# A change to a kernel

A Trainium2 kernel in raw Bass. Each change is traced through the code before it is run; then its result is given, and at the end why.

## The inputs

From the reference program:

~~~python
D_MODEL = 1024
BATCH = 1
SEQ = 1024
DEPTH = 1
DEC_BATCH = 8
DEC_SEQ = 1
PAST_LEN = 4096
PAGE_SIZE = 128
N_GROUPS = 4
W_GRP = D_MODEL // N_GROUPS
HEAD_DIM = 64
H_A = W_GRP // HEAD_DIM
H_C = W_GRP // HEAD_DIM
H_M = 4
HEAD_DIM_M = W_GRP // H_M
G_B = 4
GB_DIM = W_GRP // G_B
CHUNK = 128
QBLK = 128
C_PAIRS = ((128, 1), (512, 4), (2048, 16))
C_WIN = 2048
N_MEM = 256
N_BUCKETS = 32
MAX_DIST = 2048
CONV_W = 3
D_FF = ((8 * D_MODEL // 3 + 127) // 128) * 128
FORGET_BIAS_MEAN = 2.0
EPS = 1e-6
NEG = -1e30
PROJ_WIDTHS = (W_GRP, W_GRP, W_GRP, H_A, W_GRP, W_GRP, W_GRP, W_GRP, W_GRP, W_GRP)
D_IN = sum(PROJ_WIDTHS)
kernel_name = 'hybrid_fox_sgu_dilated_mem_decoder_step'
_drawn_inputs = setup_inputs
def setup_inputs(seed: int = 0) -> dict:
    key = jax.random.key(seed)
    ks = iter(jax.random.split(key, 40))
    def nrm(shape, scale=1.0):
        return scale * jax.random.normal(next(ks), shape, jnp.float32)
    n_pages = PAST_LEN // PAGE_SIZE
    n_used = DEC_BATCH * n_pages
    n_pool = n_used + (n_used + 3) // 4
    cw = min(C_WIN, PAST_LEN)
    page_table = jax.random.permutation(next(ks), n_pool)[:n_used].reshape(DEC_BATCH, n_pages).astype(jnp.int32)
    return {
        'x_prompt': nrm((BATCH, SEQ, D_MODEL)),
        'x_sample': nrm((DEC_BATCH, DEC_SEQ, D_MODEL)),
        'mem_prompt': nrm((BATCH, N_MEM, D_MODEL)),
        'cache_a_k': nrm((DEPTH, n_pool, PAGE_SIZE, H_A, HEAD_DIM)),
        'cache_a_v': nrm((DEPTH, n_pool, PAGE_SIZE, H_A, HEAD_DIM)),
        'cache_a_logf': jax.nn.log_sigmoid(FORGET_BIAS_MEAN + nrm((DEPTH, n_pool, PAGE_SIZE, H_A))),
        'cache_c_k': nrm((DEPTH, DEC_BATCH, cw, H_C, HEAD_DIM)),
        'cache_c_v': nrm((DEPTH, DEC_BATCH, cw, H_C, HEAD_DIM)),
        'cache_mem_k': nrm((DEPTH, DEC_BATCH, N_MEM, H_M, HEAD_DIM_M)),
        'cache_mem_v': nrm((DEPTH, DEC_BATCH, N_MEM, H_M, HEAD_DIM_M)),
        'state_ffn_conv': nrm((DEPTH, DEC_BATCH, CONV_W - 1, 2 * D_FF)),
        'page_table': page_table,
        'norm_mix': 1.0 + nrm((DEPTH, D_MODEL), 0.02),
        'w_in': nrm((DEPTH, D_MODEL, D_IN), D_MODEL ** -0.5),
        'b_forget': FORGET_BIAS_MEAN + nrm((DEPTH, H_A), 0.5),
        'qk_gain': 1.0 + nrm((DEPTH, 6, HEAD_DIM), 0.02),
        'w_spatial': nrm((DEPTH, G_B, CHUNK, CHUNK), CHUNK ** -0.5),
        'b_spatial': 1.0 + nrm((DEPTH, G_B, CHUNK), 0.1),
        'rel_bias': nrm((N_BUCKETS, H_C), 0.1),
        'norm_mem': 1.0 + nrm((DEPTH, D_MODEL), 0.02),
        'w_mem_kv': nrm((DEPTH, D_MODEL, 2 * W_GRP), D_MODEL ** -0.5),
        'norm_out': 1.0 + nrm((DEPTH, D_MODEL), 0.02),
        'w_out': nrm((DEPTH, D_MODEL, D_MODEL), D_MODEL ** -0.5),
        'norm_ffn': 1.0 + nrm((DEPTH, D_MODEL), 0.02),
        'w_up': nrm((DEPTH, D_MODEL, 2 * D_FF), D_MODEL ** -0.5),
        'conv_w': nrm((DEPTH, CONV_W, 2 * D_FF), CONV_W ** -0.5),
        'conv_b': nrm((DEPTH, 2 * D_FF), 0.02),
        'w_down': nrm((DEPTH, D_FF, D_MODEL), D_FF ** -0.5),
    }
def setup_inputs(seed=0):
    import zlib
    import numpy as np
    out = dict(_drawn_inputs(seed))
    spreads = {}
    factors = {'norm_mix': 2.825,
     'norm_mem': 2.837,
     'norm_out': 3.573,
     'norm_ffn': 2.936,
     'conv_b': 5.106}
    for name, (base, spread) in spreads.items():
        noise = np.random.default_rng([zlib.crc32(name.encode()), seed]).standard_normal(out[name].shape)
        drawn = base * np.exp(spread * noise) if base else spread * noise
        out[name] = jnp.asarray(drawn.astype(out[name].dtype))
    for name, factor in factors.items():
        out[name] = (out[name] * factor).astype(out[name].dtype)
    return out
~~~

## The kernel

This version passes the check below. Parts that the changes do not touch are left out, as marked.

~~~python
import math
import numpy as np
import concourse.bass as bass
from concourse import mybir
from concourse.alu_op_type import AluOpType as ALU
from contextlib import ExitStack
P = 128
DM, SEQ, NSAMP, NMEM = 1024, 1024, 8, 256
COLS = NSAMP + SEQ
KC = DM // P
NT = SEQ // P
WG, HD, NH = 256, 64, 4
DFF = 2816
FT = DFF // P
# ... lines 15 to 23 left out
NSET = 12
# ... lines 25 to 61 left out
for _n, _w in (("id", P), ("one", P), ("u", P), ("lm", 3), ("dm", 32), ("e8", 32), ("rs", 32)):
# ... lines 63 to 72 left out
def build(nc, t):
# ... lines 74 to 78 left out
    with ctx:
# ... lines 80 to 82 left out
        def at(name, shape, dt=f32, off=None):
            size = int(np.prod(shape[1:])) * 4
            size = (size + 31) // 32 * 32
            o = cur[0] if off is None else off
            if off is None:
                cur[0] += size
            assert o + size <= end, (name, o + size - end)
            return nc.alloc_sbuf_tensor_at(name, list(shape), dt, offset=o), o + size
# ... lines 91 to 113 left out
        row2 = [hoff + 8 * COLS * i for i in range(7)]
        qst = at("qst", [P, 2, NT, P], f32, row2[0])[0]; kst = at("kst", [P, 2, NT, P], f32, row2[1])[0]
        qst0 = at("qst0", [P, NT, P], f32, u10_0)[0]
        kst0 = at("kst0", [P, NT, P], f32, 224416)[0]
        qhl = at("qhl", [P, 2, SEQ], f32r, row2[2])[0]; khh = at("khh", [P, 2, SEQ], f32r, row2[3])[0]
        q1c = at("q1c", [P, 2, SEQ], f32r, row2[4])[0]; klc = at("klc", [HD + 2, 2, SEQ], f32r, row2[5])[0]
        vring, o = at("vring", [P, 4, 4, WG], f32, row2[6])
        CUT = NT - 1
        FREE = CUT * P
        assert o <= cur[0]
        R = cur[0]
        o = R
        NW = 12
        whi, o = at("whi", [P, NW, 512], f32r, o); wlo, o = at("wlo", [P, NW, 512], f32r, o)
        wst, o = at("wst", [P, 4, 512], f32, o)
        zo, o = at("zo", [P, 4, 512], f32, o)
        sq, o = at("sq", [P, 2, 512], f32, o)
        tok1_off = o
        cut_tails = sq[0:HD, 0, WG:2 * WG].rearrange("p (a c) -> p a c", a=2)
        o += 4096
        ob, o = at("ob", [P, 2, WG], f32, o)
        wsT, o = at("wsT", [P, NH, P], f32, o)
        crow, o = at("crow", [4 * NT, 3, P], f32r, o)
        pidx, o = at("pidx", [P, 2], i32, o)
        pidx_end = o
        lft = at("lft", [P, 2, NH, P], f32, u10_0)[0]
        lmask = at("lmask", [P, 2 * NH * P], f32, pidx_end)[0]
        lscan = at("lscan", [P, 2 * NH * P], f32, 224416)[0]
        rtab = at("rtab", [4, NR], f32, 224416)[0]
        relb = at("relb", [32, NH], f32, 224416 + 4608)[0]
        o2 = R
        oN, o2 = at("oN", [P, NT, DM], f32, o2)
        att0 = o2
# ... lines 147 to 153 stand in the diff
        osqj, o2 = at("osqj", [P, WG], f32, o2)
        toe0 = o2
        assert o2 == R + 24576 * 2 + 2 * 2048
        toeA, o2 = at("toeA", [P, SEQ], f32, o2)
        mkd, o2 = at("mkd", [P, NSET, WG], f32, o2)
        lg0 = o2
        lg, o2 = at("lg", [P, 2, SEQ], f32, o2)
        pts, o2 = at("pts", [P, 2, NT, P], f32, o2)
        osq = at("osq", [P, DM], f32, lg0)[0]
        acc8 = at("acc8", [NSAMP, NH, NH, HD], f32, toe0)[0]
        o = max(o, o2)
        zs, o = at("zs", [NSAMP, 2308], f32, o)
        sA, o = at("sA", [P, 8, PAGES, NH], f32, o)
        accx = at("accx", [NSAMP, 2, NH, HD], f32, o - 4096)[0]
        lfp = at("lfp", [P, 2, PSZ * NH], f32, o)[0]
        tok_off = [o - 4096, tok1_off]
        bias0 = o
        biasA, o = at("biasA", [P, 4, 8 * PAGES // 4, NH], f32, o)
        bias_k = at("bias_k", [P, 4, 8 * PAGES // 4, NH], f32, pidx_end)[0]
        oS = at("oS", [NSAMP, 4, WG], f32, bias0)[0]
        tok_off += [o, o + 4096]
        qb, o = at("qb", [P, 8, WG], f32, o)
        tok = [at(f"tok{i}", [P, DM], f32, tok_off[i])[0] for i in range(4)]
        ring, o = at("ring", [P, 4, 4, WG], f32, o)
        x7 = at("x7", [P, 7, 516], f32, o - 16384)[0]
        coh = at("coh", [32, NR + 320], f32, bias0 + 4096 + 1024)[0]
        wost1 = at("wost1", [P, KC, P], f32, o)[0]
        wost0 = at("wost0", [P, KC, P], f32, u10_0)[0]
        prod8 = at("prod8", [NSAMP, 2, WG], f32, u10_0 + 4096)[0]
        HC = 258
        H2 = 2 * HC
        Q = R
        x2off = end - KC * COLS * 4
# ... lines 187 to 209 left out
        upr.append(at("upr1", [P, 7, 512], f32, o6 - 14336)[0])
# ... lines 211 to 224 left out
        HK = FT // 2
# ... lines 226 to 231 left out
        w_a = [at(f"wa{k}", [P, 512], f32, wa_off[k])[0] for k in range(HK)]
        w_b = [at(f"wb{k}", [P, 512], f32, set1 + 2048 * k)[0] for k in range(HK)]
        bh, bl, wh, wl, wr = [], [], [], [], []
        for n, o5 in enumerate((set0, set0 + 8256, set0 + 16512, spare)):
            h_, o6 = at(f"bh{n}", [P, H2], f32r, o5)
            bh.append(h_)
            h_, o6 = at(f"bl{n}", [P, H2], f32r, o6)
            bl.append(h_)
            h_, o6 = at(f"wh{n}", [P, 512], f32r, o6)
            wh.append(h_)
            wr.append(at(f"wr{n}", [P, 512], f32, o6)[0])
            h_, o6 = at(f"wl{n}", [P, 512], f32r, o6)
            wl.append(h_)
# ... lines 245 to 251 left out
        ps = ctx.enter_context(nc.psum_tensor("ps", [P, 8, 512], f32))
# ... lines 253 to 260 left out
        ident, ones, ustr = cv("id"), cv("one"), cv("u")
# ... lines 262 to 276 left out
        def S(name):
            if name not in sems:
                sems[name] = ctx.enter_context(nc.semaphore(name))
            return sems[name]
# ... lines 281 to 325 left out
        def chunk_turns():
            turns = {u: [] for u in range(-1, NU)}
            for b in range(1, 5):
                for kc in range(KC):
                    turns[UI[(b - 1, kc if kc < 4 else 7)]].append(POS[b] * KC + kc)
# ... lines 331 to 342 left out
        for u_ in range(NU):
            acc_ += k_room[u_]
            while n_ < NKP and acc_ * NKP >= (n_ + 1) * sum(k_room.values()) * 0.999:
                K_AT[u_].append(n_)
# ... lines 347 to 381 left out
        HEADS = [(ATT, hh) for hh in range(NH)] + [(MEMG, 0), (MEMG, 2)] + [(DIL, hh) for hh in range(NH)]
        PAIR = [0, 0, 1, 1, 2, 3, 4, 4, 5, 5]
        PAIR_GROUP = [ATT, ATT, MEMG, MEMG, DIL, DIL]
        STEPS = len(HEADS) * NT
        VCOL = [slice(0, HD + 1), slice(HD + 1, 2 * HD + 2)]
        DORD = [4, 5, 6, 7, 0, 1, 2, 3]
        S3_, S1_, S2_, S4_, A11_, A12_, A22_ = range(7)
        PROD = [("P1", 0)]
        for p in range(FT):
            PROD += [("P5", p), ("P6", p), ("P2", p), ("P7", p)] + ([("P1", p + 1)] if p + 1 < FT else []) \
                + [("P4", p), ("P3", p)]
        p_no = {x: n + 1 for n, x in enumerate(PROD)}
        NPROD = len(PROD)
        slotX, slotY, slotW, slotF = [0], [1], [2], [3]
        for p in range(FT):
            slotX.append(slotF[p]); slotY.append(slotW[p]); slotW.append(slotX[p]); slotF.append(slotY[p])
        PHASE = ["P1", "P2", "P6", "P7", "P4", "P5", "P3"]
        NSTEP = len(PHASE) * HK
        def step_of(phase, k):
            return PHASE.index(phase) * HK + k
        def col_half(c):
            return slice(0, H2) if c == 0 else slice(H2, COLS)
        def operand(st):
            ph, k = PHASE[st // HK], st % HK
            f = k if ph in ("P1", "P6", "P7", "P5") else HK + k
            return act_t[f][:, col_half(1 if ph in ("P7", "P3") else 0)]
        def weight(st):
            ph, k = PHASE[st // HK], st % HK
            return (w_a[k] if ph in ("P1", "P7") else w_b[k] if ph in ("P2", "P5") else wr[st % 4])[:, :]
        RING_NO = {}
        for ph_ in ("P1", "P6", "P4", "P3"):
            for k_ in range(HK):
                RING_NO[step_of(ph_, k_)] = len(RING_NO)
# ... lines 415 to 425 stand in the diff
                if k_ == 1:
                    SUM_BETWEEN[step_of(ph_, k_)].append((name_, k_))
                else:
                    SUM_BEHIND[step_of(ph_, k_) - 1].append((name_, k_))
            SUM_BEHIND[step_of("P7", k_)].append(("T4", k_))
            SUM_BETWEEN[step_of("P4", k_)] += [("S1", k_), ("S2b", k_)]
            SUM_BEFORE[step_of("P5", k_) - 2].append(("T1", k_))
        SUM_BEHIND[29].append(("x12", 0))
        SUM_BEHIND[37].append(("x22", 0))
        SUM_BEHIND[40].append(("x21", 0))
        VEC_NO = {}
        EVICT_AT = {step_of(ph_, HK - 1) + 2: ph_ for ph_ in PHASE[1:-1]}
        for st_ in range(NSTEP):
            first_, second_ = (SUM_BETWEEN, SUM_BEFORE) if st_ in EVICT_AT else (SUM_BEFORE, SUM_BETWEEN)
            for x_ in first_[st_] + second_[st_] + SUM_BEHIND[st_]:
                VEC_NO[x_] = 2 * FT + len(VEC_NO) + 1
        MV0, ST0 = 21, 3 * FT
        EVICT = ["P2", "P6", "P7", "P4", "P5", "P3"]
        def xq(mi, ni):
            return scr_x2[4 * mi:4 * mi + 4, :, col_half(ni)].rearrange("d p c -> p d c")
        OUT_AT = {"P2": (xq0, 0, 0), "P6": (xq1, 0, 1), "P7": (xq2, 1, 1), "P4": (xq0, 1, 0), "P5": (xq2, 1, 1), "P3": (xq1, 0, 1)}
        XT = [7, 6, 5, 4, 3, 2, 1, 0, "S"]
        SX = {0: 0, 2: 1, 3: 2, 1: 3}
        qdil = oN[:, :, WG:2 * WG]
        OCOL = {ATT: 0, DIL: WG, MEMG: 3 * WG}
        ALTERNATE = [7, 0, 6, 1, 5, 2, 4, 3]
        ALTERNATE_0 = [6, 0, 7, 1, 5, 2, 4, 3]
        PREP_TWO = {0: "k0", 2: "k1", 4: "q1", 6: "q0"}
        PREP_MEM = {0: "k0", 2: "q0", 6: "q1"}
        def two(H):
            return HEADS[H][0] != MEMG
        def prep_piece(H, s):
            if H + 1 >= len(HEADS):
                return None
            return (PREP_TWO if two(H + 1) else PREP_MEM).get(s)
        def gcol(H, r0):
            return ssx[r0:r0 + HD, 11 + HEADS[H][0]:12 + HEADS[H][0]]
        def nblk(g):
            return qtile(g) + 1 if two(g // NT) else 4
        def qtile(g):
            H, s = divmod(g, NT)
            return s if not two(H) else ALTERNATE_0[s] if H == 0 else ALTERNATE[s] if H + 1 < len(HEADS) else NT - 1 - s
        big_to = [0]
        for g_ in range(STEPS):
            big_to.append(big_to[-1] + (nblk(g_) > 4))
        FIRST = {"k0": 4, "k1": 5, "q1": 6, "q0": 7}
        prep_list = [(H, p) for H in range(len(HEADS)) for p in ((PREP_TWO if two(H) else PREP_MEM).values() if H else FIRST)]
# ... lines 473 to 489 left out
        for k_ in range(32, NVA):
            v_step[k_] = max(v_step[k_], M0 + 6)
        V_AT = {}
        for k_, g_ in enumerate(v_step):
            V_AT.setdefault(g_, []).append(k_)
# ... lines 495 to 502 left out
        H2_ORDER = [f for k_ in range(HK) for f in ((k_, HK + k_) if k_ >= 4 else (HK + k_,))]
# ... lines 504 to 511 left out
        for k_ in range(NV):
            if vset(k_)[2]:
                SET_END[v_step[k_]] = SET_END.get(v_step[k_], []) + [(vset(k_)[0], k_)]
# ... lines 515 to 521 left out
        def _(sp):
# ... lines 523 to 674 left out
            for g in range(STEPS):
# ... lines 676 to 688 left out
                if g == 20:
                    sp.dma_start(oN[:, :, 2 * WG:3 * WG], scr_b.rearrange("(t p) c -> p t c", p=P)).then_inc(S("ob_ld"), 16)
# ... lines 691 to 806 left out
            def wb_load(n):
                if n >= 4:
                    sp.wait_ge(S(f"tok_ld{n % 4}"), wb_total(n - 4))
                if n >= HK:
                    sp.wait_ge(S("st_lo"), ST0 + step_of("P2", n - HK) + 1)
                src = down_w(0, HK + n) if n < HK else down_w(1, n - HK)
                sp.dma_start(w_b[n % HK][:, :], src).then_inc(S(f"tok_ld{n % 4}"), 16)
            def ring_load(st):
                ph, k = PHASE[st // HK], st % HK
# ... lines 816 to 818 left out
                sp.dma_start(wr[st % 4][:, :], down_w(mi, HK + k)).then_inc(S(f"ring_ld{n % 4}"), 16)
# ... lines 820 to 852 left out
            for k in range(8, HK):
# ... lines 854 to 861 left out
            for k in range(HK):
# ... lines 863 to 868 left out
            for st in range(HK, NSTEP):
                ph, k = PHASE[st // HK], st % HK
                if st in RING_NO:
                    ring_load(st)
                if HK < st <= 2 * HK:
# ... lines 874 to 899 left out
            def wait(self, name, c):
                if c > self.cur.get(name, 0):
                    self.cur[name] = c
                    self.eng.wait_ge(S(name), c)
# ... lines 904 to 929 left out
        def _(pe):
# ... lines 931 to 975 left out
            def prep(H, piece):
# ... lines 977 to 986 left out
                nb = 2 if piece == "k0" and not two(H) else 4
# ... lines 988 to 990 left out
            def slot_free(g):
                if g >= 2:
                    T_.wait("s_nm" if two((g - 2) // NT) else "s_exp", g - 1)
            def qk(g):
                H, s = divmod(g, NT)
                W = P * nblk(g)
# ... lines 997 to 1003 left out
                if s == 1 and two(H):
                    T_.wait("p_lo", PN[(H, "q0")])
                if s == 4 and not two(H):
                    T_.wait("p_lo", PN[(H, "q1")])
                if s == 0:
                    T_.wait("p_lo", PN[(H, "q1" if two(H) else "q0")])
# ... lines 1010 to 1020 left out
                if two(H):
                    q0 = qtile(g) * P
                    for c in range(0, W, 512):
                        w = min(512, W - c)
# ... lines 1025 to 1118 left out
            def tp(g):
                nb = nblk(g)
                T_.wait("s_exp", g + 1)
                T_.wait("s_eva", g)
                for j in range(min(nb, 4)):
                    i = pe.transpose(ps[:, 4, j * P:(j + 1) * P], lg[:, g % 2, j * P:(j + 1) * P], ident)
                i.then_inc(S("s_tpa"), 1)
                if nb > 4:
                    T_.wait("s_evb", big_to[g])
                    T_.wait("tail_cp", 2)
                    for j in range(4, nb):
                        i = pe.transpose(ps[:, 5, (j - 4) * P:(j - 3) * P], lg[:, g % 2, j * P:(j + 1) * P], ident)
                    i.then_inc(S("s_tpb"), 1)
            def pv_(g):
# ... lines 1133 to 1138 left out
                T_.wait("s_o", g)
                for j in range(nb):
                    if two(H):
# ... lines 1142 to 1164 left out
            def turn(x):
# ... lines 1166 to 1169 left out
                if x == 2:
                    T_.wait("den_cp", 1)
                    T_.wait("s_o", STEPS)
# ... lines 1173 to 1177 left out
                for j in range(KC):
                    src = oS[:, j // 2, (j % 2) * P:(j % 2 + 1) * P] if tt == "S" else oN[:, tt, j * P:(j + 1) * P]
# ... lines 1180 to 1247 left out
            pe.wait_ge(S("s_exp"), STEPS)
# ... lines 1249 to 1343 left out
            for st in range(NSTEP):
                ph, k = PHASE[st // HK], st % HK
# ... lines 1346 to 1349 left out
                for j in range(4):
# ... lines 1351 to 1353 left out
                    for ch in range(2):
# ... lines 1355 to 1357 left out
                        m = pe.matmul(out, lo_, bh[n][:, cs], start=False, stop=(k == HK - 1), skip_group_check=not fresh)
                        if k == HK - 1 and (j < 3 and ch == 1 or j == 3 and ch == 0 and st == NSTEP - 1):
# ... lines 1360 to 1362 left out
        def _(act):
# ... lines 1364 to 1369 left out
            def x_hi(i):
# ... lines 1371 to 1374 left out
                act.activation(hhi[:, kc, c], xslot(i), ACT.Copy, scale=gain[:, g, kc:kc + 1]).then_inc(S("x_hi"), 1)
            def tok_square(i):
                _, n, c = TOK[i]
                act.wait_ge(S(f"tok_ld{i % 4}"), 16 * (i // 4 + 1))
                act.activation(tok[i % 4][0:n], tok[i % 4][0:n], ACT.Square, accum_out=ssx[0:n, c:c + 1]).then_inc(S("x_sq"), 1)
# ... lines 1380 to 1416 left out
            def evict(u, k):
# ... lines 1418 to 1433 left out
                if b in COPY:
# ... lines 1435 to 1437 left out
                    m = act.activation(dst[:, c0:c0 + w], z[:, c0:c0 + w], ACT.Copy, scale=rx)
                if b == 2:
                    m = act.activation(dst[:, 0:512], z[:, :], ACT.Gelu_apprx_tanh, scale=rx)
                if b in NORM:
# ... lines 1442 to 1444 left out
                    if u == NU - 1:
                        act.activation(dst[:, c0:c0 + nh * HD], z[:, c0:c0 + nh * HD], ACT.Copy, scale=rx)
                    m = act.activation(sq[0:r, NI[k] % 2, 0:nh * HD], z[:, c0:c0 + nh * HD], ACT.Square, scale=rx)
# ... lines 1448 to 1460 left out
                if k == (1, NT - 1):
                    act.wait_ge(S("forget"), 1)
                    act.activation(fb[:, :], fb[:, :], ACT.Exp).then_inc(S("fb_act"), 1)
                    act.wait_ge(S("fb_act"), 1)
                    act.activation(fb[:, :], fb[:, :], ACT.Ln, bias=1.0).then_inc(S("fb_act"), 1)
                if k == (2, 4):
                    act.wait_ge(S("csum_pe"), 2)
                    act.activation(crow[:, 0, :], ps[0:32, 7, 64:64 + P], ACT.Copy).then_inc(S("crow"), 1)
                    act.activation(crow[:, 2, :], ones[0:32, :], ACT.Copy, scale=0.0).then_inc(S("crow"), 1)
# ... lines 1470 to 1474 left out
            def first_hi(piece):
# ... lines 1476 to 1478 left out
                if piece[0] == "q":
                    act.activation(qhl[0:HD, 0, a:a + n], z, ACT.Copy, scale=gcol(0, 0))
                    m = act.activation(q1c[0:HD, 0, a:a + n], z, ACT.Copy, scale=gcol(0, 0))
# ... lines 1482 to 1486 left out
                T_.wait("p_lo", PN[(0, piece)])
                act.activation(cut_tails[:, i, :], ps[0:HD, FIRST[piece], FREE - 512:512], ACT.Copy).then_inc(S("tail_cp"), 1)
            def tail_hi():
                T_.wait("tail_cp", 2)
                act.activation(khh[HD:P, 0, FREE:SEQ], cut_tails[:, 0, :], ACT.Copy)
                act.activation(khh[0:HD, 0, FREE:SEQ], cut_tails[:, 0, :], ACT.Copy)
                act.activation(qhl[0:HD, 0, FREE:SEQ], cut_tails[:, 1, :], ACT.Copy, scale=gcol(0, 0))
                act.activation(q1c[0:HD, 0, FREE:SEQ], cut_tails[:, 1, :], ACT.Copy, scale=gcol(0, 0)).then_inc(S("tail_hi"), 1)
            def hi(H, piece):
                T_.wait("p_tp", PN[(H, piece)])
                i, p = int(piece[1]), H % 2
                if not two(H):
                    for a in range(2):
                        r0 = a * HD
                        if piece[0] == "q":
                            m = act.activation((q1c if i else qhl)[0:HD, p, a * 512:(a + 1) * 512], ps[r0:r0 + HD, 3, 0:512], ACT.Copy,
                                               scale=gcol(H, r0))
                        else:
                            c, z = slice(a * NMEM, (a + 1) * NMEM), ps[r0:r0 + HD, 3, 0:NMEM]
                            act.activation(khh[HD:P, p, c], z, ACT.Copy)
                            m = act.activation(khh[0:HD, p, c], z, ACT.Copy)
                    m.then_inc(S("p_hi"), 1)
                    return
                c, r0 = slice(i * 512, i * 512 + 512), p * HD
                if piece[0] == "q":
                    z = ps[r0:r0 + HD, pbank(H, piece), 0:512]
                    act.activation(qhl[0:HD, p, c], z, ACT.Copy, scale=gcol(H, r0))
                    m = act.activation(q1c[0:HD, p, c], z, ACT.Copy, scale=gcol(H, r0))
                else:
                    z = ps[r0:r0 + HD, pbank(H, piece), 0:512]
                    act.activation(khh[HD:P, p, c], z, ACT.Copy)
                    m = act.activation(khh[0:HD, p, c], z, ACT.Copy)
                m.then_inc(S("p_hi"), 1)
# ... lines 1520 to 1529 stand in the diff
                        m = act.activation(lg[:, g % 2, c], SBANK(g % 2)[:, c], ACT.Exp, bias=nm[:, g % 2, 1 + a:2 + a])
                m.then_inc(S("s_exp"), 1)
            def eva(g):
                nb = min(4, nblk(g))
                T_.wait("s_tpa", g + 1)
                T_.wait("s_pv", g - 1)
                act.activation(pts[:, g % 2, 0:nb, :].rearrange("p b c -> p (b c)"), ps[:, 4, 0:nb * P],
                               ACT.Copy).then_inc(S("s_eva"), 1)
            def set_copy(n, k):
                T_.wait("v_used", k + 1)
                for s4 in range(4):
                    T_.wait(f"zo_out{s4}", 16 * sum(n_out[m[0]] for m in prompt_no if prompt_no[m] % 4 == s4 and m[0] != 2))
                act.activation(mkd[:, n, :], ps[:, 7, 0:WG], ACT.Copy).then_inc(S("acc_cp"), 1)
            def samp_exp(half):
                T_.wait("sub", half + 1)
                v = sA[:, 4 * half:4 * half + 4].rearrange("p b g h -> p (b g h)")
                act.activation(v, v, ACT.Exp).then_inc(S("e_act"), 1)
            def samp_exp_cm(g, s_):
                T_.wait("sub", 2 + g)
                v = s_[:, :, :, :].rearrange("p c b h -> p (c b h)")
                act.activation(v, v, ACT.Exp).then_inc(S("e_act"), 1)
            def samp_exp_new():
                T_.wait("en_sub", 2)
                for g in range(2):
                    act.activation(small[0:8, g, 136:140], small[0:8, g, 136:140], ACT.Exp).then_inc(S("en_act"), 1)
            sq_no = [0]
            def o_square(x, tt):
                T_.wait("o_sq", sq_no[0])
                act.activation(osqj[:, :], oN[:, tt, x * WG:(x + 1) * WG], ACT.Square,
                               accum_out=sso[:, 8 * SX[x] + tt:8 * SX[x] + tt + 1]).then_inc(S("o_sq"), 1)
                sq_no[0] += 1
            def w_out_hi(d):
                act.wait_ge(S("wo_gain"), d + 1)
# ... lines 1563 to 1573 left out
            act.activation(fb[:, 0:1], fb[:, 0:1], ACT.Exp)
# ... lines 1575 to 1579 left out
            for g in range(STEPS + 4):
# ... lines 1581 to 1588 left out
                if g >= STEPS - 4:
                    T_.wait("s_o", g - 3)
                    o_square(1, qtile(g - 4))
# ... lines 1592 to 1609 left out
                if 36 <= g < 52:
                    T_.wait("ob_ld", 16)
                    T_.wait("dve_set", 7)
                    T_.wait("s_o", 4 * NT)
                    o_square((0, 2)[(g - 36) // 8], (g - 36) % 8)
                if 52 <= g < 60:
                    T_.wait("s_o", 6 * NT)
# ... lines 1617 to 1620 left out
            def o_square_sample(g):
                act.wait_ge(S("o_sq"), 32 + g)
                act.activation(osq[0:8, g * WG:(g + 1) * WG], oS[:, g, :], ACT.Square,
                               accum_out=sso[0:8, 32 + g:33 + g]).then_inc(S("o_sq"), 1)
# ... lines 1625 to 1639 left out
            def scale_x2(d):
# ... lines 1641 to 1644 left out
                act.activation(hgl[:, 0:COLS] if d == KC - 1 else src, src, ACT.Copy, scale=gain[:, 3, kc:kc + 1])\
# ... lines 1646 to 1733 left out
            act.activation(rstd_bc[:, 0:KC + 1], ps[:, 6, 0:KC + 1], ACT.Sqrt, scale=1.0 / DM, bias=epsc[:, 0:1]).then_inc(S("ms_cp"), 1)
            u3_copy(0)
            w_vec(1)
            def tails(u, ft):
                act.activation(u10[:, ft, 0:2].unsqueeze(1), u[:, COLS - 2:COLS].unsqueeze(1), ACT.Copy)
                act.activation(u10[:, ft, 2:10].unsqueeze(1), u[:, 0:NSAMP].unsqueeze(1), ACT.Copy)
            def affine(dst, u, ft):
                act.activation(dst[:, NSAMP:COLS], u[:, NSAMP:COLS], ACT.Identity, scale=conv[:, 2, ft:ft + 1],
                               bias=conv[:, 3, ft:ft + 1]).then_inc(S("aff"), 1)
# ... lines 1743 to 1757 left out
            def b_hi(st):
                ph, k = PHASE[st // HK], st % HK
# ... lines 1760 to 1763 left out
                if ph in ("P1", "P2"):
                    f = k + (HK if ph == "P2" else 0)
# ... lines 1766 to 1769 left out
            def w_hi(st):
                ph, k = PHASE[st // HK], st % HK
# ... lines 1772 to 1781 left out
            def p1_copy(j):
                act.wait_ge(S("pair_done"), j + 1) if j < 3 else act.wait_ge(S("p_done"), NPROD + HK)
# ... lines 1784 to 1818 left out
            for st in range(4, NSTEP):
                if st == HK + 1:
# ... lines 1821 to 1823 left out
                if st == HK + 1:
# ... lines 1825 to 1828 left out
        def _(dve):
            chain = [0]
            def link(ins):
                chain[0] += 1
                ins.then_inc(S("dve_chain"), 1)
                dve.wait_ge(S("dve_chain"), chain[0])
# ... lines 1835 to 1873 left out
            def page_scan():
# ... lines 1875 to 1882 left out
                dve.tensor_tensor(lmask[:, :].rearrange("p (s g) -> p s g", g=PAGES),
                                  sc[:, :, PAGES - 1:PAGES].broadcast_to([P, 2 * NH * P // PAGES, PAGES]), sc, ALU.subtract)\
# ... lines 1885 to 1890 left out
            def k_mul(n):
                kv = ring[:, n % 4]
                dve.tensor_tensor(kv, kv, qb[:, n // 8:n // 8 + 1, :].broadcast_to([P, 4, WG]), ALU.mult).then_inc(S("dve_chain"), 1)
                chain[0] += 1
                multiplied[n] = chain[0]
# ... lines 1896 to 1908 left out
            def finish_norm(k):
# ... lines 1910 to 1916 left out
                rn = rsn[0:r, i % 2, 0:nh].unsqueeze(2).broadcast_to([r, nh, HD])
# ... lines 1918 to 1927 left out
                for a in gained:
                    w = dst[:, a * WG:(a + 1) * WG].rearrange("p (h e) -> p h e", e=HD)
                    m = dve.tensor_tensor(w, w, gq[0:r, g0 + a:g0 + a + 1, :].broadcast_to([r, NH, HD]), ALU.mult)
# ... lines 1931 to 1962 left out
            def new_key(g):
# ... lines 1964 to 1975 left out
                link(dve.tensor_tensor(d, sn.unsqueeze(1).broadcast_to([8, 8, NH]),
# ... lines 1977 to 1994 left out
            def subtract_a(half):
                T_.wait("gmax", half + 1)
                mb = small[:, 0, 64:96].rearrange("p (b h) -> p b h", b=8)
                for b in range(4 * half, 4 * half + 4):
                    i = dve.tensor_tensor(sA[:, b], sA[:, b], mb[:, b:b + 1, :].broadcast_to([P, PAGES, NH]), ALU.subtract)
                i.then_inc(S("sub"), 1)
            def subtract_cm(g):
# ... lines 2002 to 2006 left out
                dve.tensor_tensor(v, v, m.unsqueeze(1).broadcast_to([P, nc_, 32]), ALU.subtract).then_inc(S("sub"), 1)
# ... lines 2008 to 2027 left out
            for u, k in enumerate(units[0:NU - 2]):
# ... lines 2029 to 2032 left out
                def granule(n):
# ... lines 2034 to 2036 left out
                    dve.wait_ge(S("dve_chain"), multiplied[n])
# ... lines 2038 to 2089 left out
            def lo(H, piece):
                T_.wait("p_hi", PN[(H, piece)])
                i, p = int(piece[1]), H % 2
                if not two(H):
# ... lines 2094 to 2122 left out
                    m = dve.tensor_tensor(klc[0:HD, 0, a:a + n], z, khh[0:HD, 0, a:a + n].bitcast(f32), ALU.subtract)
                m.then_inc(S("p_lo"), 1)
            def tail_lo():
                T_.wait("tail_hi", 1)
                dve.tensor_tensor(klc[0:HD, 0, FREE:SEQ], cut_tails[:, 0, :], khh[0:HD, 0, FREE:SEQ].bitcast(f32), ALU.subtract)
                dve.scalar_tensor_tensor(out=qhl[HD:P, 0, FREE:SEQ], in0=cut_tails[:, 1, :], scalar=gcol(0, 0),
                                         in1=qhl[0:HD, 0, FREE:SEQ].bitcast(f32), op0=ALU.mult, op1=ALU.subtract)\
                    .then_inc(S("tail_lo"), 1)
            def score(g):
                H, s = divmod(g, NT)
                grp, hh = HEADS[H]
                W = P * nblk(g)
                T_.wait("s_qk", g + 1)
                if two(H):
                    if grp == ATT:
                        T_.wait("toeA_ld", 16)
                        bias_ = toeA[:, 0:W][:, ::-1]
                    else:
                        T_.wait(f"toeC_ld{hh % 2}", 16 * (hh // 2 + 1))
                        bias_ = toeC[:, hh % 2, 0:W][:, ::-1]
                    if g >= 2:
                        T_.wait("s_tpa", g - 1)
                        T_.wait("s_tpb", big_to[g - 1])
                    dve.tensor_tensor_reduce(out=lg[:, g % 2, 0:W], in0=SBANK(g % 2)[:, 0:W], in1=bias_, scale=-1.0,
                                             scalar=3.0e38, op0=ALU.add, op1=ALU.min, accum_out=nm[:, g % 2, 0:1])\
                        .then_inc(S("s_nm"), 1)
                else:
                    T_.wait("s_exp", g - 1)
                    dve.tensor_reduce(out=nm[:, g % 2, 1:3], in_=SBANK(g % 2)[:, 0:W].rearrange("p (a c) -> p a c", a=2), axis=AX.X,
                                      op=ALU.max, negate=True).then_inc(S("s_nm"), 1)
            def evb(g):
                nb = nblk(g)
                if nb > 4:
                    T_.wait("s_tpb", big_to[g + 1])
# ... lines 2157 to 2180 stand in the diff
                kv = ring[0:nk, i % 4]
                T_.wait("qb_ld", 32 if grp == DIL else 48)
                T_.wait(f"ring_ld{i % 4}", k_total(NKA + i))
                dve.tensor_tensor(kv, kv, (qdil if grp == DIL else qb)[0:nk, b0:b0 + 4, :], ALU.mult).then_inc(S("dve_chain"), 1)
                chain[0] += 1
                multiplied[NKA + i] = chain[0]
            def cm_sum(i):
                grp, c, b0 = cm[i]
                nk = CROWS[c] if grp == DIL else P
                kv = ring[0:nk, i % 4]
                T_.wait("dve_chain", multiplied[NKA + i])
                dst = (sC if grp == DIL else sM)[0:nk, c, b0:b0 + 4, :]
                dve.tensor_reduce(out=dst, in_=kv.rearrange("p b (h e) -> p (b h) e", e=HD), axis=AX.X, op=ALU.add)\
                    .then_inc(S("k_used"), 1)
            def dil_bias():
                T_.wait("k_used", NKA + 6)
                for c in range(3):
                    nk = CROWS[c]
                    m = dve.tensor_tensor(sC[0:nk, c], sC[0:nk, c], bsamp[0:nk, c:c + 1, :].broadcast_to([nk, 8, NH]),
                                          ALU.add)
                link(m)
            def w_out(d):
                dve.wait_ge(S(f"wgt_ld{d % 2}"), 16 * (d // 2 + 1))
                g = gain[:, 2, :].unsqueeze(2).broadcast_to([P, KC, P])
                dve.tensor_tensor(wost(d)[:, :, :], wost(d)[:, :, :], g, ALU.mult).then_inc(S("wo_gain"), 1)
            def w_out_lo(d):
                dve.wait_ge(S("wo_hi"), d + 1)
                dve.tensor_tensor(wolo[:, d % 2], wost(d)[:, :, :], woh(d).bitcast(f32), ALU.subtract)\
                    .then_inc(S("wo_split"), 1)
            def scale_early(tt):
                T_.wait("rs_o", 2)
                dve.tensor_scalar(oN[:, tt, 0:WG], oN[:, tt, 0:WG], rso[:, tt:tt + 1], None, ALU.mult)
                v = oN[:, tt, 2 * WG:4 * WG].rearrange("p (g c) -> p g c", g=2)
                dve.tensor_tensor(v, v, rso[:, 8 + tt:24 + tt:8].unsqueeze(2).broadcast_to([P, 2, WG]), ALU.mult)
            def scale_last(x):
                tt = XT[x]
                T_.wait("rs_o", 3 if x < 2 else 4 if x < 5 else 5)
                dve.tensor_scalar(oN[:, tt, WG:2 * WG], oN[:, tt, WG:2 * WG], rso[:, 24 + tt:25 + tt], None, ALU.mult)\
# ... lines 2219 to 2222 left out
            def bc(ap):
                return ap.unsqueeze(2).broadcast_to([8, NH, HD])
# ... lines 2225 to 2229 left out
            def sample_out(g):
# ... lines 2231 to 2240 left out
                if g < 2:
                    link(dve.tensor_tensor(dd, den, en, ALU.add))
                    link(dve.reciprocal(rd, dd))
                    link(dve.tensor_tensor(by_head(prod8[:, 0, :]), by_head(vv), bc(en), ALU.mult))
                    link(dve.tensor_tensor(prod8[:, 0, :], prod8[:, 0, :], acc, ALU.add))
                    dve.tensor_tensor(by_head(oS[:, pos, :]), by_head(prod8[:, 0, :]), bc(rd), ALU.mult)\
                        .then_inc(S("oS"), 1)
                    dve.wait_ge(S("oS"), g + 2)
                else:
                    link(dve.reciprocal(rd, den))
                    dve.tensor_tensor(by_head(oS[:, pos, :]), by_head(acc), bc(rd), ALU.mult).then_inc(S("oS"), 1)
            def turn_lo(x):
                r = NSAMP if XT[x] == "S" else P
                dve.wait_ge(S("o_hi"), x + 1)
                dve.tensor_tensor(ocols(hlo, x), OBANK(x, r), ocols(hhi, x).bitcast(f32), ALU.subtract).then_inc(S("o_lo"), 1)
            reduce_sq(units[NU - 2])
            new_key(0)
            first_lo("k0")
            finish_norm(units[NU - 3])
            first_lo("k1")
            first_lo("q1")
            finish_norm(units[NU - 2])
            first_lo("q0")
            dve.wait_ge(S("ob_out0"), 64)
            dve.wait_ge(S("ob_out1"), 64)
            dve.wait_ge(S("crow_dram"), 64)
            score(0)
            forget_bias(0)
            tail_lo()
            reduce_sq(units[NU - 1])
            dve.memset(vst.rearrange("p a t e -> p (a t) e")[:, :, 0:2 * HD + 2:2 * HD + 1], 1.0).then_inc(S("dve_set"), 1)
            dve.memset(sso[:, :], 1.0)
            dve.memset(sC[:, :, :, :], NEG)
# ... lines 2274 to 2279 stand in the diff
                piece = prep_piece(*divmod(g - 1, NT)) if g > 1 else None
                if g == 2:
                    lo(1, "k0")
                    dve.wait_ge(S("p_lo"), PN[(1, "k0")])
                    dve.memset(ps[:, 7, 0:WG], 0.0).then_inc(S("dve_set"), 1)
                    dve.wait_ge(S("dve_set"), 7)
                    maxima(0, 0, 4)
                if g == 4:
                    finish_norm(units[NU - 1])
                if piece:
                    lo((g - 1) // NT + 1, piece)
                if g in K_STEP:
                    n = K_STEP[g]
                    T_.wait(f"ring_ld{n % 4}", k_total(n))
                    k_mul(n)
                if g - 1 in K_STEP:
                    n = K_STEP[g - 1]
                    T_.wait("dve_chain", multiplied[n])
                    k_sum(n)
                if g >= 3:
                    out(g - 3)
                if g in TURN_MAX:
                    column_max(TURN_MAX[g])
                if g in SEND_MAX:
                    max_copy(SEND_MAX[g])
                if g == 4:
                    subtract_a(0)
                if g == 32:
                    forget_bias(1)
                    maxima(0, 4, 8)
                if g == 35:
                    subtract_a(1)
                    new_weight(0)
# ... lines 2313 to 2368 left out
            dve.tensor_tensor(oS[:, :, :], oS[:, :, :], rso[0:8, 32:36].unsqueeze(2).broadcast_to([8, 4, WG]), ALU.mult)\
# ... lines 2370 to 2437 left out
            def bt(a):
                return a.unsqueeze(2).broadcast_to([P, 2 * FT, NSAMP])
# ... lines 2440 to 2543 left out
            def w_lo(st):
                ph, k = PHASE[st // HK], st % HK
# ... lines 2546 to 2555 left out
            def down_sum(name, k):
                top1, top2 = act_t[k][:, col_half(0)], act_t[k][:, col_half(1)]
                bot1, bot2 = act_t[HK + k][:, col_half(0)], act_t[HK + k][:, col_half(1)]
                wa, wb = w_a[k][:, :], w_b[k][:, :]
                if name == "T3":
# ... lines 2561 to 2565 left out
                    i = H2_ORDER.index(HK + k)
# ... lines 2567 to 2580 left out
                if name == "S3":
                    dve.wait_ge(S(f"tok_ld{(HK + k) % 4}"), wb_total(HK + k))
                    dve.wait_ge(S("st_lo"), ST0 + step_of("P1", k) + 1)
                    summed(wa, wa, wb, ALU.subtract)
                if name == "S2":
                    made("S3", k)
                    raw = ring_landed(step_of("P6", k))
                    summed(raw, raw, wa, ALU.subtract)
                if name == "S1":
                    made("S3", k)
# ... lines 2591 to 2604 left out
            def evict(ph, j):
                e = EVICT.index(ph)
                end = (PHASE.index(ph) + 1) * HK
# ... lines 2608 to 2633 left out
            for c in range(FT):
# ... lines 2635 to 2647 left out
                    taps(c - 1, ua, va, c - 1, 2)
                c11(c)
                if c:
                    gated(c - 1)
                else:
                    dve.wait_ge(S("ms_cp"), 1)
                    dve.reciprocal(rstd_bc[:, 0:KC + 1], rstd_bc[:, 0:KC + 1]).then_inc(S("stat"), 1)
                if more:
                    w_low(c + 1, 2, S3_, S1_ + 1)
                else:
                    b_lo(1)
                c22(c)
                if c:
                    c22_scale(c)
                if more:
                    w_low(c + 1, 3, S2_, S4_ + 1)
                else:
                    w_lo(0)
                    w_lo(1)
                    b_lo(2)
                    w_lo(2)
                if c == 0:
                    c22_scale(c)
                c21(c)
                sample_g(c)
            c12(FT - 1)
            sample_a(FT - 1)
            b_lo(3)
            w_lo(3)
            taps(FT - 1, ug, vg, 2 * FT - 1, 1)
            taps(FT - 1, ua, va, FT - 1, 2)
            gated(FT - 1)
            for st in range(4, NSTEP):
                ph = EVICT_AT.get(st)
# ... lines 2682 to 2687 stand in the diff
                b_lo(st)
# ... lines 2689 to 2696 stand in the diff
                        down_sum(name, k)
                for name, k in SUM_BEHIND[st]:
                    down_sum(name, k)
            for j in range(4):
                evict("P3", j)
        @block.gpsimd
        def _(pool):
            pool.memset(nhalf[:, :], -0.5).then_inc(S("pool_chain"), 1)
            chain = [1]
            def inverse_rms(out, src, width, done, value):
                r = src.shape[0]
                n = src.shape[1]
                pool.tensor_scalar(out, src, 1.0 / width, EPS, ALU.mult, ALU.add).then_inc(S("pool_chain"), 1)
                chain[0] += 1
                pool.wait_ge(S("pool_chain"), chain[0])
                pool.tensor_tensor(out, out, nhalf[0:r, 0:n], ALU.pow).then_inc(S(done), 1)
            pool.wait_ge(S("ca_ld"), 48)
            for i in range(2):
                pool.indirect_dma_start(out=lfp[:, i, :], out_offset=None, in_=lfpool,
                                        in_offset=bass.IndirectOffsetOnAxis(ap=pidx[:, i:i + 1], axis=0))\
                    .then_inc(S("lfp_ld"), 16)
            pool.wait_ge(S("x_sq"), 2)
            inverse_rms(rsx[:, 9:11], ssx[:, 9:11], DM, "rs_row", 1)
            def v_load(k):
                if k >= 4:
                    pool.wait_ge(S("v_used"), k - 3)
                if k < NVA:
                    pool.indirect_dma_start(out=vring[:, k % 4].rearrange("p r c -> p (r c)"), out_offset=None, in_=vrows,
                                            in_offset=bass.IndirectOffsetOnAxis(ap=gtab[:, 0, k:k + 1], axis=0))\
                        .then_inc(S(f"vr_ld{k % 4}"), 16)
                else:
                    cm_load(pool, vring[:, k % 4], k - NVA, S(f"vr_ld{k % 4}"), "v")
            for u, k in enumerate(units):
                if k == (0, "S"):
# ... lines 2731 to 2783 left out
def kernel(x_prompt, x_sample, mem_prompt, cache_a_k, cache_a_v, cache_a_logf, cache_c_k, cache_c_v,
# ... lines 2785 to 2795 left out
    wide = lambda v: np.broadcast_to(a(v).reshape(1, -1), (P, a(v).size))
# ... lines 2797 to 2839 left out
~~~

## The check

Each version is built for the chip and then run in the instruction-level simulator with its race detector on. The run must end, and the outputs must be finite and agree with the reference within bounds. A version can fail by a data race, a semaphore race, a deadlock, NaN or inf, wrong values, a read of memory that it has not written, or a refusal by the build. The simulator fills memory that was never written with NaN and refuses most reads of bytes that still belong to an earlier tile.

## Change 1, to the kernel above

~~~diff
--- before.py
+++ after.py
@@ -147,7 +147,7 @@
         toeC, o2 = at("toeC", [P, 2, SEQ], f32, o2)
         vst, o2 = at("vst", [P, 2, NT, 2 * HD + 2], f32, o2)
         nm, o2 = at("nm", [P, 2, 3], f32, o2)
-        rc, o2 = at("rc", [P, 2, 2], f32, o2)
+        rc, o2 = at("rc", [P, 2, 4], f32, o2)
         sC, o2 = at("sC", [P, 3, 8, NH], f32, o2); sM, o2 = at("sM", [P, 2, 8, NH], f32, o2)
         small, o2 = at("small", [P, 3, 32 * 5], f32, o2)
         sso, o2 = at("sso", [P, 36], f32, o2); rso, o2 = at("rso", [P, 36], f32, o2)
@@ -415,11 +415,11 @@
         SUM_BEFORE = {st: [] for st in range(NSTEP)}
         SUM_BETWEEN = {st: [] for st in range(NSTEP)}
         SUM_BEHIND = {st: [] for st in range(NSTEP)}
-        AHEAD = [7 + k_ if k_ < 5 else 2 * k_ + 2 for k_ in range(HK)]
+        AHEAD = [7 + k_ if k_ < 5 else 2 * k_ + 1 for k_ in range(HK)]
         for k_ in range(HK):
             SUM_BEHIND[AHEAD[k_]].append(("T3", k_))
         for k_ in range(HK):
-            SUM_BEHIND[15 + k_].append(("S3", k_))
+            SUM_BEHIND[15 + k_ if k_ < 7 else 17 + k_].append(("S3", k_))
         for k_ in range(HK):
             SUM_BEHIND[AHEAD[k_]].append(("T2", k_))
             for ph_, name_ in (("P6", "S2"), ("P3", "S4")):
@@ -1520,10 +1520,12 @@
             def ex(g):
                 W = P * nblk(g)
                 T_.wait("s_nm", g + 1)
+                T_.wait("s_o", g - 3)
                 if not two(g // NT):
                     T_.wait("s_tpa", g - 1)
                 if two(g // NT):
-                    m = act.activation(lg[:, g % 2, 0:W], lg[:, g % 2, 0:W], ACT.Exp, scale=-1.0, bias=nm[:, g % 2, 0:1])
+                    m = act.activation(lg[:, g % 2, 0:W], lg[:, g % 2, 0:W], ACT.Exp, scale=-1.0, bias=nm[:, g % 2, 0:1],
+                                       accum_out=rc[:, g % 2, 2 + g // 2 % 2:3 + g // 2 % 2])
                 else:
                     for a in range(2):
                         c = slice(a * NMEM, (a + 1) * NMEM)
@@ -2157,24 +2159,30 @@
                     T_.wait("s_pv", g - 1)
                     dve.tensor_copy(pts[:, g % 2, 4:nb, :].rearrange("p b c -> p (b c)"),
                                     ps[:, 5, 0:(nb - 4) * P]).then_inc(S("s_evb"), 1)
+            inverted = {}
+            def invert(g):
+                T_.wait("s_exp", g + 1)
+                if g > 3:
+                    T_.wait("s_o", g - 3 if two((g - 2) // NT) else g - 1)
+                dve.reciprocal(rc[:, g % 2, g // 2 % 2:1 + g // 2 % 2], rc[:, g % 2, 2 + g // 2 % 2:3 + g // 2 % 2]).then_inc(S("dve_chain"), 1)
+                chain[0] += 1
+                inverted[g] = chain[0]
             def out(g):
                 grp, hh = HEADS[g // NT]
                 T_.wait("s_pv", g + 1)
                 col = OCOL[grp] + hh * HD
                 if two(g // NT):
                     one, o0 = ((0, 1), (HD, 0))[(g // NT) % 2]
-                    dve.reciprocal(rc[:, g % 2, 0:1], ps[:, 6, one:one + 1]).then_inc(S("dve_chain"), 1)
-                    chain[0] += 1
-                    T_.wait("dve_chain", chain[0])
-                    dve.tensor_scalar(oN[:, qtile(g), col:col + HD], ps[:, 6, o0:o0 + HD], rc[:, g % 2, 0:1],
+                    T_.wait("dve_chain", inverted[g])
+                    dve.tensor_scalar(oN[:, qtile(g), col:col + HD], ps[:, 6, o0:o0 + HD], rc[:, g % 2, g // 2 % 2:1 + g // 2 % 2],
                                       None, ALU.mult).then_inc(S("s_o"), 1)
                 else:
                     z = ps[:, 6, 1:1 + 2 * HD].rearrange("p (a e) -> p a e", a=2)
-                    dve.reciprocal(rc[:, g % 2, :], ps[:, 6, 0:2 * HD + 2:2 * HD + 1]).then_inc(S("dve_chain"), 1)
+                    dve.reciprocal(rc[:, g % 2, 0:2], ps[:, 6, 0:2 * HD + 2:2 * HD + 1]).then_inc(S("dve_chain"), 1)
                     chain[0] += 1
                     T_.wait("dve_chain", chain[0])
                     dve.tensor_tensor(oN[:, qtile(g), col:col + 2 * HD].rearrange("p (a e) -> p a e", a=2), z,
-                                      rc[:, g % 2, :].unsqueeze(2).broadcast_to([P, 2, HD]), ALU.mult).then_inc(S("s_o"), 1)
+                                      rc[:, g % 2, 0:2].unsqueeze(2).broadcast_to([P, 2, HD]), ALU.mult).then_inc(S("s_o"), 1)
             def cm_mul(i):
                 grp, c, b0 = cm[i]
                 nk = CROWS[c] if grp == DIL else P
@@ -2274,6 +2282,8 @@
             for g in range(STEPS + 3):
                 H, s = divmod(g, NT)
                 if 0 <= g - 2 < STEPS:
+                    if two((g - 2) // NT):
+                        invert(g - 2)
                     evb(g - 2)
                 if 0 < g < STEPS:
                     score(g)
@@ -2682,6 +2692,8 @@
                 if ph:
                     evict(ph, 0)
                     evict(ph, 1)
+                    for name, k in SUM_BETWEEN[st]:
+                        down_sum(name, k)
                 else:
                     for name, k in SUM_BEFORE[st]:
                         down_sum(name, k)
@@ -2689,8 +2701,9 @@
                 if ph:
                     evict(ph, 2)
                     evict(ph, 3)
-                for name, k in SUM_BETWEEN[st]:
-                    down_sum(name, k)
+                else:
+                    for name, k in SUM_BETWEEN[st]:
+                        down_sum(name, k)
                 w_lo(st)
                 if ph:
                     for name, k in SUM_BEFORE[st]:
~~~

### Trace

1. The hunks, in order.
- `rc` grows from [P, 2, 2] to [P, 2, 4], inside the `o2` chain.
- `AHEAD` for k_ ≥ 5 goes from 2k_+2 to 2k_+1; T3 and T2 move one step earlier in `SUM_BEHIND`.
- S3 for k_ ≥ 7 moves from step 15+k_ to 17+k_.
- `ex(g)` on ScalarE gains a wait `s_o` ≥ g−3 and an `accum_out` into `rc[:, g%2, 2 + g//2%2]`.
- New `invert(g)` on VectorE: waits `s_exp`, `s_o`; reciprocal from `rc` column 2 or 3 into column 0 or 1; increments `dve_chain`.
- `out(g)` for two-heads drops its reciprocal and reads `rc[:, g%2, g//2%2]`; the MEMG branch slices `0:2`.
- The main loop calls `invert(g-2)` before `evb(g-2)`.
- At eviction steps `SUM_BETWEEN` moves in front of `b_lo(st)`.

2. Space. The old `rc` is 2·2·4 = 16 bytes, rounded by `at` to 32; the new one is 2·4·4 = 32. `o2` does not move, so `assert o2 == R + 24576 * 2 + 2 * 2048` holds.

3. Values. `score` writes −(s+bias) to `lg` and its minimum to `nm`; the Exp with `scale=-1.0` gives exp(s+bias−max). The row sum over `0:W` covers the `nblk` blocks that `tp` transposes, so it is the denominator that the ones column gave, up to summation order. `accum_out` into fp32 SBUF is legal for ScalarE. The accumulator cell is written by `ex(g)` before `invert(g)` reads it, through `s_exp` ≥ g+1 on that same instruction.

4. Accumulator cell reuse. The cell (g%2, 2+g//2%2) has period 4: g=0→(0,2), 1→(1,2), 2→(0,3), 3→(1,3), 4→(0,2). Can `ex(g)` overwrite it before `invert(g-4)` reads it? `s_o` ≥ g−3 means `out(g-4)` finished, and that waited on `inverted[g-4]`. For g=48, the first DIL step, the previous reader is `invert(28)`, covered by `s_o` ≥ 45. Closed by the new wait.

5. Reciprocal cell reuse. `invert(g)` writes (g%2, g//2%2); its last reader is `out(g-4)`, covered by `s_o` ≥ g−3. For g=48, 49, step g−2 is MEMG and reads columns 0:2 of the same parity, so the wait is g−1: 47 covers `out(46)`, 48 covers `out(47)`. For g=50 the cell (0,1) was read by `out(46)` and the wait is 47, enough. The MEMG reciprocal in `out(32)` overwrites (0, 0:2), read by `out(30)`; `out(31)` in between waits on `dve_chain` for `invert(31)`, which waited `s_o` ≥ 28, and that `invert` stands after `out(29)`, not after `out(30)`... in iteration 33 `invert(31)` precedes `out(30)`. The order from `out(30)` to `out(32)` comes instead through TensorE: `pv_(32)` waits `s_o` ≥ 32 and `out(32)` waits `s_pv` ≥ 33. Closed by that chain.

6. Deadlock in attention. `invert(g)` is issued in iteration g+2; `out(g-4)` was issued in g−1 and `out(g-2)` in g+1, both earlier. `s_exp` ≥ g+1 needs `score(g)`, issued in iteration g (`score(0)` before the loop), and `out(g-4)`. `evb(g)` already waited on the transposes behind `ex(g)`. `ex(g)` waits for `out(g-4)`, which needs `pv_(g-4)` and `eva(g-4)`; `pv_(g-3)` already waits on the same count. The place of `ex` against `eva` in the ScalarE loop is left out. `out(g)` in iteration g+3 finds `inverted[g]` set in g+2; the last, `invert(79)` in 81 and `out(79)` in 82, lie inside `range(STEPS + 3)`. All `dve_chain` waits use running `chain` values. No cycle shows.

7. Step numbers, HK = 11: P1 0–10, P2 11–21, P6 22–32, P7 33–43, P4 44–54, P5 55–65, P3 66–76. `EVICT_AT` keys: 23, 34, 45, 56, 67. New `AHEAD`: 7, 8, 9, 10, 11, 11, 13, 15, 17, 19, 21. Old: 7…11, 12, 14, …, 22. The bodies of T3 and T2, with their waits, are left out. In timing, T for k=10 now lands behind step 21, well before P6 step 32; T for k=5 lands behind step 11, after P1 step 5 was split. From k=6 on each stays at or before the P2 step 11+k, as before.

8. S3 moves later: k=7→24, 8→25, 9→26, 10→27. S2(k) does `made("S3", k)` and sits in `SUM_BEHIND[step_of("P6", k) - 1]` = 21+k: 28, 29, 30, 31, each four steps after its S3. S2(1) is in `SUM_BETWEEN[23]`, S3(1) behind 16. S3 waits on `wb_total(HK + k)`; `wb_load(HK+k)` waits `st_lo` for P2 step 11+k ≤ 21, done earlier. Could the delay let `w_b[k]` be overwritten before S3 reads it? The next writer feeds P5, step 55 on. P7 reads `w_a[k]` at 33+k, long after. A later wait on `tok_ld{n%4}` could be met by a further load on that semaphore: S3(7) waits on load 18 (semaphore 2), S3(8) on 19, S3(9) on 20, S3(10) on 21; `wb_load` n runs to 2·HK−1 = 21, so none has a later `wb_load` on its semaphore. Other users of `tok_ld` are not printed. The loads 15–17, which do have successors, keep their steps.

9. Eviction steps. `VEC_NO` already numbers `SUM_BETWEEN` before `SUM_BEFORE` for `st_ in EVICT_AT`. New order at such a step: BETWEEN, `b_lo`, `w_lo`, BEFORE, BEHIND; the relative order of sums is unchanged, so the numbering matches. Entries concerned: 23 has S2(1); 45 has S1(1), S2b(1); 67 has S4(1); 34 and 56 have none printed. S2(1) needs the ring load of step 23 into `wr[3]`; `ring_load`'s waits are left out, but its slot was last used four steps earlier, and `b_lo(23)` works on `bl`, not on `wr`. The sum now stands before `evict(ph, 2)` and `evict(ph, 3)`; it still precedes `w_lo(st)`, its consumer. S1(1) rewrites weights last read in steps before 45. Nothing printed makes these sums depend on the later evictions.

10. Weighing. The riskiest new access is the ScalarE `accum_out` write into `rc` columns 2–3, closed by `T_.wait("s_o", g - 3)` in `ex`; the MEMG-to-DIL boundary is closed by the `g - 1` branch in `invert`. The rescheduled sums keep producers before consumers in every printed line; the remaining risk is in the unprinted T3 and T2 waits. The forecast is a pass.

Verdict before the run: it passes the check (chance of passing: 80 in 100).

### Result

The version passed the check. It also gave the right result on a Trainium2 chip.

## Why change 1 passed

A near version failed with a data race:

~~~text
RaceCondition: Single-core race (core 0)
WRITE(rc_96) without proper synchronization with prior op READ(rc_96) which is DVE instruction #370, but this WRITE is only synchronized with DVE instructions through #360.
Prior Instruction I-18045 : DVE TensorScalarPtr wait:S[dve_chain]>=69 out=[dt.float32@oN_92_set+7168:[[8192, 128], [1, 64]]] in=[dt.float32@ps_set+3073:[[4096, 128], [1, 64]], dt.float32@rc_96_set:[[8, 128], [1, 1]]] op0=AluOpType.mult reverse0=False op1=AluOpType.bypass reverse1=False apply_transpose=False is_tensor_scalar_addr=False is_scalar_tensor_tensor=False is_tensor_tensor_scan=False negate_second_output=False  update:S[s_o]++1
[cut]
~~~

From that version to this one:

~~~diff
--- before.py
+++ after.py
@@ -2163,5 +2163,7 @@
             def invert(g):
                 T_.wait("s_exp", g + 1)
-                dve.reciprocal(rc[:, g % 2, 0:1], rc[:, g % 2, 2 + g // 2 % 2:3 + g // 2 % 2]).then_inc(S("dve_chain"), 1)
+                if g > 3:
+                    T_.wait("s_o", g - 3 if two((g - 2) // NT) else g - 1)
+                dve.reciprocal(rc[:, g % 2, g // 2 % 2:1 + g // 2 % 2], rc[:, g % 2, 2 + g // 2 % 2:3 + g // 2 % 2]).then_inc(S("dve_chain"), 1)
                 chain[0] += 1
                 inverted[g] = chain[0]
@@ -2173,5 +2175,5 @@
                     one, o0 = ((0, 1), (HD, 0))[(g // NT) % 2]
                     T_.wait("dve_chain", inverted[g])
-                    dve.tensor_scalar(oN[:, qtile(g), col:col + HD], ps[:, 6, o0:o0 + HD], rc[:, g % 2, 0:1],
+                    dve.tensor_scalar(oN[:, qtile(g), col:col + HD], ps[:, 6, o0:o0 + HD], rc[:, g % 2, g // 2 % 2:1 + g // 2 % 2],
                                       None, ALU.mult).then_inc(S("s_o"), 1)
                 else:
~~~

The weak place is `rc` columns 0–1. The reciprocal moved from `out` into `invert`, an iteration earlier. It thereby lost the chain that ordered it before: `out(g)` waits `s_pv` ≥ g+1 and `pv_(g)` waits `s_o` ≥ g.

In the near version `invert(g)` wrote `rc[:, g % 2, 0:1]`, which `out(g-2)` had read one iteration before, and the wait in `ex` covers only `out(g-4)`. The message's read, I-18045, has `oN` offset 7168 (tile 7, column 0), `ps` offset 3073 (bank 6, `o0` = 1) and `rc` offset 0. That is `out(2)`, since `ALTERNATE_0[2]` is 7. The printed lines do not name the write; by the code, the next write to that cell after `out(2)` is the reciprocal of `invert(4)`.

The deciding rule comes from the message: a write must be synchronized with the earlier read, even when both are VectorE instructions. The Trainium skill's page "VectorE: DVE Perf Modes" measures only the read-after-write case on one engine.

The passing version alternates the column by `g // 2 % 2`, so the last reader is `out(g-4)`, covered by `T_.wait("s_o", g - 3 ...)`; the last reader of the cell that `invert(4)` writes is now `out(0)`, while `out(2)` reads column 1. At g = 48 and 49 the MEMG `out(g-2)` read columns `0:2`, and the `g - 1` branch covers it. The near version on a chip: not run.

The trace in hindsight. Step 5 decided it: it closes the cell that raced in the near version, though step 10 ranked the `accum_out` write as riskier.

Step 6, "`evb(g)` already waited on the transposes": it waits only when `nb > 4`. Step 7, "at or before the P2 step 11+k, as before": the old `AHEAD` for k=10 was 22, after P2 step 21. Step 8, "Other users of `tok_ld` are not printed": `tok_square` is printed and waits on it; the other loads that increment it are left out.

Steps 8 and 9 rested on left-out lines: the range of `wb_load`, the next writer of `w_b[k]`, what S1 rewrites, what `b_lo` touches, and the waits of `ring_load`. The result settles these, the T3/T2 waits and the order of `ex` against `eva` for this check.

To carry over. When an instruction is moved earlier, out of a function whose waits ordered it, find the last reader of the cell it writes, on the same engine too, and name the semaphore count that covers that reader. Repeat this at boundaries where another branch reads the buffer with a wider slice.
